# A change to a kernel

A Trainium2 kernel in raw Bass. Each change is traced through the code before it is run; then its result is given, and at the end why.

## The inputs

From the reference program:

~~~python
D_MODEL = 2048
BATCH = 1
SEQ = 256
DEPTH = 1
MEM_LEN = 256
EPS = 1e-6
GN_EPS = 1e-5
ROPE_THETA = 10000.0
HEAD_DIM = 64
ATT_Q_HEADS = 16
ATT_KV_HEADS = 2
ATT_WIDTH = ATT_Q_HEADS * HEAD_DIM
WINDOW = 128
BLOCK = 128
RET_HEADS = 4
RET_HEAD_DIM = 256
RET_WIDTH = RET_HEADS * RET_HEAD_DIM
RET_CHUNK = 128
MIX_WIDTH = ATT_WIDTH + RET_WIDTH
ATT_KV_WIDTH = ATT_KV_HEADS * HEAD_DIM
IN_COLS = ATT_WIDTH + 2 * ATT_KV_WIDTH + 4 * RET_WIDTH
XATT_HEADS = 4
XATT_HEAD_DIM = 128
XATT_WIDTH = XATT_HEADS * XATT_HEAD_DIM
PEER_HEADS = 8
PEER_N_KEYS = 128
PEER_N_EXPERTS = PEER_N_KEYS * PEER_N_KEYS
PEER_QUERY_DIM = 256
PEER_HALF_DIM = PEER_QUERY_DIM // 2
PEER_TOPK = 16
PEER_TOKEN_BLOCK = 128
kernel_name = "hymba_swa_retnet_peer_hybrid"
_drawn_inputs = setup_inputs
def setup_inputs(seed: int = 0) -> dict:
    key = jax.random.key(seed)
    ks = jax.random.split(key, 24)
    nrm = jax.random.normal
    f32 = jnp.float32
    def gain(k, n):
        return 1.0 + 0.02 * nrm(k, (DEPTH, n), f32)
    x = nrm(ks[0], (BATCH, SEQ, D_MODEL), f32)
    mem = nrm(ks[1], (BATCH, MEM_LEN, D_MODEL), f32)
    offsets = jax.random.randint(ks[2], (BATCH, 1), 0, 4096, dtype=jnp.int32)
    positions = offsets + jnp.arange(SEQ, dtype=jnp.int32)[None, :]
    return {
        "x": x,
        "mem": mem,
        "positions": positions,
        "mix_norm_gain": gain(ks[3], D_MODEL),
        "w_in": nrm(ks[4], (DEPTH, D_MODEL, IN_COLS), f32) * D_MODEL ** -0.5,
        "att_sinks": nrm(ks[5], (DEPTH, ATT_Q_HEADS), f32),
        "att_out_gain": gain(ks[6], ATT_WIDTH),
        "ret_out_gain": gain(ks[7], RET_WIDTH),
        "w_out": nrm(ks[8], (DEPTH, MIX_WIDTH, D_MODEL), f32) * MIX_WIDTH ** -0.5,
        "cross_norm_gain": gain(ks[9], D_MODEL),
        "mem_norm_gain": gain(ks[10], D_MODEL),
        "w_xq": nrm(ks[11], (DEPTH, D_MODEL, XATT_WIDTH), f32) * D_MODEL ** -0.5,
        "w_xk": nrm(ks[12], (DEPTH, D_MODEL, XATT_WIDTH), f32) * D_MODEL ** -0.5,
        "w_xv": nrm(ks[13], (DEPTH, D_MODEL, XATT_WIDTH), f32) * D_MODEL ** -0.5,
        "w_xo": nrm(ks[14], (DEPTH, XATT_WIDTH, D_MODEL), f32) * XATT_WIDTH ** -0.5,
        "ffn_norm_gain": gain(ks[15], D_MODEL),
        "w_peer_q": nrm(ks[16], (DEPTH, D_MODEL, PEER_HEADS * PEER_QUERY_DIM), f32) * D_MODEL ** -0.5,
        "peer_sub_keys": nrm(ks[17], (DEPTH, PEER_HEADS, 2, PEER_N_KEYS, PEER_HALF_DIM), f32) * PEER_HALF_DIM ** -0.5,
        "peer_u": nrm(ks[18], (DEPTH, PEER_N_EXPERTS, D_MODEL), f32) * D_MODEL ** -0.5,
        "peer_v": nrm(ks[19], (DEPTH, PEER_N_EXPERTS, D_MODEL), f32) * (PEER_HEADS * PEER_TOPK) ** -0.5,
        "final_norm_gain": 1.0 + 0.02 * nrm(ks[20], (D_MODEL,), f32),
    }
def setup_inputs(seed=0):
    import zlib
    import numpy as np
    out = dict(_drawn_inputs(seed))
    spreads = {}
    factors = {'att_sinks': 8.0,
     'att_out_gain': 4.74,
     'ret_out_gain': 8.0,
     'cross_norm_gain': 8.0,
     'mem_norm_gain': 8.0,
     'ffn_norm_gain': 52.975,
     'final_norm_gain': 8.286}
    for name, (base, spread) in spreads.items():
        noise = np.random.default_rng([zlib.crc32(name.encode()), seed]).standard_normal(out[name].shape)
        drawn = base * np.exp(spread * noise) if base else spread * noise
        out[name] = __import__('jax').numpy.asarray(drawn.astype(out[name].dtype))
    for name, factor in factors.items():
        out[name] = (out[name] * factor).astype(out[name].dtype)
    return out
~~~

## The kernel

This version passes the check below. Parts that the changes do not touch are left out, as marked.

~~~python
from contextlib import ExitStack
import concourse.bass as bass
from concourse import mybir
F32 = mybir.dt.float32
F32R = mybir.dt.float32r
BF16 = mybir.dt.bfloat16
I32 = mybir.dt.int32
U32 = mybir.dt.uint32
ALU = mybir.AluOpType
ACT = mybir.ActivationFunctionType
AX = mybir.AxisListType.X
P = 128
T = 256
TB = T // P
D = 2048
DC = D // P
EPS = 1e-6
GN_EPS = 1e-5
HD, QH, KVH = 64, 16, 2
RH, RD = 4, 256
XH, XD = 4, 128
PH, NK, TOPK = 8, 128, 16
# ... lines 23 to 25 left out
IN_COLS = 5376
PW = 1024
RAW = 4
SPL = 3
BODY = 12
IN_TILES = [(0, 512), (512, 512), (1024, 256)] + [(QR + 512 * n, 512) for n in range(8)]
W_IN = 0
W_XK = W_IN + DC * IN_COLS // PW
W_OUT = W_XK + 8
W_XQ = W_OUT + 32
W_XV = W_XQ + 8
W_XO = W_XV + 8
W_PQ = W_XO + 8
FRONT = W_PQ + 32
U0 = FRONT
# ... lines 41 to 47 left out
N_XV = N_XQ + 1
N_XO = N_XV + 4
N_PQ = N_XO + 4
A_X, A_MEM, A_Y, A_X1, A_MEM2, A_O, A_X2, A_NORMED = 0, 8, 16, 24, 32, 40, 44, 52
# ... lines 52 to 63 left out
Y_AT = TB * IN_COLS
# ... lines 65 to 84 left out
GAIN_AT = IOTA_AT - 5 * DC
ONES_AT = SMALL_AT + 64
DIAG_AT = ONES_AT + P
RB_AT = DIAG_AT + T
BN_AT = RB_AT + T
assert BN_AT + 64 <= GAIN_AT
# ... lines 91 to 103 stand in the diff
A_SS, A_VAR, A_ROOT, A_R = 40, 72, 104, 136
R_VAR, R_ROOT, R_R = 168, 176, 184
MX, ES, SD, RV = 192, 200, 208, 216
# ... lines 107 to 113 left out
def hymba_layer(nc, x, mem, x_t, mem_t, pos, gain_cols, last_gain_d, w_front, w_u, w_v, sub_keys, sinks,
                ident_d, iota_d, mask_d, decay_d, zx_d, inv_d, x2_dram, out):
    ctx = ExitStack()
    with ctx:
        def sb(name, shape, dt=F32):
# ... lines 119 to 124 stand in the diff
        wlo = sb("wlo", [P, SPL, PW], F32R)
        iota = sb("iota", [P, P], BF16)
        stats = sb("stats", [P, 240])
        of_u = ExitStack()
        i1_table = of_u.enter_context(nc.sbuf_tensor("i1_table", [P, T], F32))
        hot2_row = of_u.enter_context(nc.sbuf_tensor("hot2_row", [P, 2, P], BF16))
        hot1_rows = of_u.enter_context(nc.sbuf_tensor("hot1_rows", [P, 2, 2, 3, P], BF16))
        of_u.close()
# ... lines 133 to 135 left out
        first = ExitStack()
        xh = first.enter_context(nc.sbuf_tensor("xh", [P, DC, T], F32R))
        xl = first.enter_context(nc.sbuf_tensor("xl", [P, DC, T], F32R))
        first.close()
        x2_back = sb("x2_back", [P, TB, D])
# ... lines 141 to 146 stand in the diff
            for d in dims:
                n *= d
            v = big[:, off:off + n]
            if len(dims) == 2:
                v = v.rearrange("p (a b) -> p a b", a=dims[0])
            if len(dims) == 3:
                v = v.rearrange("p (a b c) -> p a b c", a=dims[0], b=dims[1])
            if len(dims) == 4:
                v = v.rearrange("p (a b c d) -> p a b c d", a=dims[0], b=dims[1], c=dims[2])
            return v
# ... lines 157 to 159 left out
        Y = at(Y_AT, TB, D)
# ... lines 161 to 183 left out
        GAIN = at(GAIN_AT, 5, DC)
        ONES = at(ONES_AT, P)
        DIAG = at(DIAG_AT, TB, P)
        RB = at(RB_AT, T)
        BN = at(BN_AT, TB * RH, 6)
        MV = at(BN_AT + 48, TB * RH, 2)
        TMP = at(TMP_AT, DC, T)
        FINAL = at(0, TB, D)
        X1 = at(X1_AT, TB, D)
# ... lines 193 to 198 left out
        S = at(S_AT, TB * PH, 2 * NK)
# ... lines 200 to 202 left out
        lo_done = sem("lo_done")
        lo_v_done = sem("lo_v_done")
        used = sem("used")
# ... lines 206 to 212 left out
        diag_ready, rb_ready, rb_out, rescaled = sem("diag_ready"), sem("rb_ready"), sem("rb_out"), sem("rescaled")
        xT_ready, xh_ready, xl_ready = sem("xT_ready"), sem("xh_ready"), sem("xl_ready")
        angles, sincos = sem("angles"), sem("sincos")
        tile_out = sem("tile_out")
# ... lines 217 to 234 left out
        y_out = [sem(f"y_out{i}") for i in range(2)]
        def act_source(first_count, m):
            if first_count == A_X:
# ... lines 238 to 248 stand in the diff
            def load(n0, j, source, split=lo_done):
                sp.wait_ge(split, n0 + (j - RAW + 1))
                sp.dma_start(raw[:, j % RAW, :], source).then_inc(raw_in[j % RAW], 16)
# ... lines 252 to 277 left out
            for tb in range(TB):
                for half in (0, 1):
                    sp.wait_ge(y_out[half], tb + 1)
                    cols = slice(half * 1024, (half + 1) * 1024)
                    sp.dma_start(out[0, tb * P:(tb + 1) * P, cols], x2_back[:, tb, cols]).then_inc(out_done, 16)
            sp.wait_ge(out_done, 64)
        @block.gpsimd
        def _(pool):
            def rest_of(n0, j):
                pool.wait_ge(hi_done, n0 + (j + 1))
                nc.gpsimd.tensor_tensor(wlo[:, j % SPL, :], raw[:, j % RAW, :], whi[:, j % SPL, :],
                                        ALU.subtract).then_inc(lo_done, 1)
# ... lines 290 to 299 left out
        def _(act):
            steps = [0]
            act.dma_start(GAIN, gain_cols.rearrange("p (a b) -> p a b", a=5)).then_inc(gain_in, 16)
            for q in range(4):
                act.dma_start(XT[:, 4 * q:4 * q + 4, :], x_t[:, 4 * q:4 * q + 4, :]).then_inc(xT_in[q], 16)
            def load_rows(k):
                tb, cols = k // 2, slice(k % 2 * 1024, (k % 2 + 1) * 1024)
                act.dma_start(Y[:, tb, cols], x[0, tb * P:(tb + 1) * P, cols]).then_inc(x_in[tb], 16)
            def load_memory_rows(k):
                tb, cols = k // 2, slice(k % 2 * 1024, (k % 2 + 1) * 1024)
                act.dma_start(at(MEM_AT, TB, D)[:, tb, cols], mem[0, tb * P:(tb + 1) * P, cols]).then_inc(mem_in[tb], 16)
            def load_ident(_):
                act.dma_start(ident, ident_d).then_inc(ident_in, 16)
            def square_sum(src, col, unread):
                steps[0] += 1
                nc.scalar.activation(unread, src, ACT.Square, accum_out=stats[:, SS + col:SS + col + 1]).then_inc(squares, 1)
                act.wait_ge(squares, steps[0])
            def root(n, var, to, cols):
                act.wait_ge(var_ready, n)
                nc.scalar.activation(stats[:, to:to + cols], stats[:, var:var + cols], ACT.Sqrt).then_inc(root_ready, 1)
            def high(j, n0=0):
                act.wait_ge(raw_in[j % RAW], (n0 + (j // RAW * RAW + RAW)) * (16 // RAW))
                if not (isinstance(n0, int) and n0 + j < SPL):
                    act.wait_ge(used, n0 + (j - SPL + 1))
                nc.scalar.activation(whi[:, j % SPL, :], raw[:, j % RAW, :], ACT.Copy).then_inc(hi_done, 1)
            def split_high(v, b):
# ... lines 326 to 343 stand in the diff
            def exps(b):
                act.wait_ge(exp_in, b + 1)
                n, k = BATCH[b][3] - BATCH[b][2], BATCH[b][4]
                nc.scalar.activation(PR[:, 0:n * k], PR[:, 0:n * k], ACT.Exp)
                nc.scalar.activation(stats[:, ES:ES + n], stats[:, SD:SD + n], ACT.Exp).then_inc(exp_out, 1)
            def square_x(tb):
                act.wait_ge(x_in[tb], 32)
                square_sum(Y[:, tb, :], N_X + tb, at(QAT_AT, D))
            def square_mem(tb):
                act.wait_ge(mem_in[tb], 32)
                square_sum(at(MEM_AT, TB, D)[:, tb, :], N_MEM + tb, at(QAT_AT, D))
            def square_x1(tb):
                act.wait_ge(tile_out, N_OUT)
# ... lines 357 to 363 stand in the diff
            def load_memory(h):
                act.wait_ge(o_out, len(BATCH))
                act.dma_start(MEMT[:, 8 * h:8 * h + 8, :], mem_t[:, 8 * h:8 * h + 8, :]).then_inc(memT_in[h], 16)
            def gates(tb):
                act.wait_ge(tile_out, N_IN)
# ... lines 369 to 372 left out
            def load_keys(_):
                act.wait_ge(tile_out, N_OUT)
                act.dma_start(SK, sub_keys.rearrange("p (a b) -> p a b", a=HP)).then_inc(keys_in, 16)
            def cross_exps(_):
                act.wait_ge(x_max, 1)
                for h in range(XH):
                    for tb in range(TB):
                        k = h * TB + tb
                        ins = nc.scalar.activation(PX[:, k, :], ps[:, 4 + h, tb * T:(tb + 1) * T], ACT.Exp,
                                                   bias=stats[:, NM + k:NM + k + 1], scale=stats[:, SC + tb:SC + tb + 1],
                                                   accum_out=stats[:, SM + k:SM + k + 1])
                ins.then_inc(x_exp, 1)
            def store_x2(tb):
                act.wait_ge(tile_out, N_XO)
                act.dma_start(x2_dram[tb * P:(tb + 1) * P, :], X1[:, tb, :]).then_inc(x2_out, 16)
# ... lines 388 to 394 stand in the diff
                  "root_att": lambda _: root(3, A_VAR, A_ROOT, 32), "root_ret": lambda _: root(4, R_VAR, R_ROOT, 8),
                  "root_x1": lambda _: root(5, VAR + N_X1, ROOT + N_X1, 2),
                  "root_x2": lambda _: root(6, VAR + N_X2, ROOT + N_X2, 2),
# ... lines 398 to 400 left out
            for j in range(U0):
# ... lines 402 to 438 left out
            def high_v(n0, j):
                act.wait_ge(raw_in[j % RAW], (n0 + (j // RAW * RAW + RAW + V0 // RAW * RAW)) * (16 // RAW))
                act.wait_ge(used, n0 + (V0 + j - SPL + 1))
                nc.scalar.activation(whi[:, (V0 + j) % SPL, :], raw[:, j % RAW, :], ACT.Copy).then_inc(hi_done, 1)
            def gated_high(k0, k):
                nc.scalar.activation(gate_hi[:, k % 2, :], W[:, k0 + k, :], ACT.Copy).then_inc(ghi_done, 1)
# ... lines 445 to 451 left out
            act.wait_ge(used, V0)
# ... lines 453 to 484 left out
            for tb in range(TB):
                act.wait_ge(last_r, tb + 1)
                act.wait_ge(gained_right, tb + 1)
                nc.scalar.activation(x2_back[:, tb, 1024:D], FINAL[:, tb, 1024:D], ACT.Copy,
                                     scale=stats[:, R + N_LAST + tb:R + N_LAST + tb + 1]).then_inc(y_out[1], 1)
        @block.vector
        def _(dve):
            n = [0]
            def step(ins):
                n[0] += 1
                ins.then_inc(dve_step, 1)
                dve.wait_ge(dve_step, n[0])
            def inverse_root(count, var, rt, to, cols, ready=None):
# ... lines 498 to 502 left out
                step(nc.vector.tensor_scalar(t, t, -0.5, 1.5, ALU.mult, ALU.add))
# ... lines 504 to 508 left out
            def variances(which):
                dve.wait_ge(squares, which + 2)
                nc.vector.tensor_scalar(stats[:, VAR + which:VAR + which + 2], stats[:, SS + which:SS + which + 2], 1.0 / D, EPS,
                                        ALU.mult, ALU.add).then_inc(var_ready, 1)
            def inverse_rms(count, which):
# ... lines 514 to 525 stand in the diff
                    ins = nc.vector.tensor_scalar(DIAG[:, tb, :], ident, stats[:, R + which + tb:R + which + tb + 1], None, ALU.mult)
# ... lines 527 to 533 stand in the diff
                split_low(A_X, b)
            variances(N_X)
            inverse_rms(1, N_X)
            dve.wait_ge(const_in, 7 * 16)
            step(nc.vector.tensor_copy(iota[:, :], IOTA_F32))
# ... lines 539 to 542 left out
            for k, shift in ((0, 0.0), (1, 0.25)):
                step(nc.vector.tensor_scalar(TF[:, k, :], ANG[:, 2, :], 0.15915494309189535, shift, ALU.mult, ALU.add))
                step(nc.vector.tensor_copy(TURN[:, k, :], TF[:, k, :]))
                step(nc.vector.tensor_copy(TF[:, k, :], TURN[:, k, :]))
                step(nc.vector.scalar_tensor_tensor(ANG[:, k, :], TF[:, k, :], -C1, ANG[:, 2, :], ALU.mult, ALU.add))
# ... lines 548 to 557 left out
            def in_tile(t):
                c0, w = IN_TILES[t]
                dve.wait_ge(used, TILE_END[t])
# ... lines 561 to 563 left out
                ins.then_inc(tile_out, 1)
                dve.wait_ge(tile_out, 1 + t)
            ropes = [0]
            def rope(tb, c0, heads, half, tab):
# ... lines 568 to 577 left out
                nc.vector.tensor_tensor(x2, t[0], t[2], ALU.add).then_inc(roped, 1)
# ... lines 579 to 595 left out
            def softmax_in(b):
# ... lines 597 to 604 left out
                nc.vector.scalar_tensor_tensor(pr, src, HD ** -0.5, mask, ALU.mult, ALU.add).then_inc(scores_read, 1)
# ... lines 606 to 612 left out
                nc.vector.tensor_tensor(pr, pr, mx.unsqueeze(2).broadcast_to([P, m, w]), ALU.subtract).then_inc(exp_in, 1)
# ... lines 614 to 640 left out
            def inner_decay(r):
                dve.wait_ge(inner, r + 1)
                nc.vector.tensor_tensor(IT[:, r], ps[:, 6, 0:T].rearrange("p (a b) -> p a b", a=TB),
                                        DEC[:, r, :].unsqueeze(1).broadcast_to([P, TB, P]), ALU.mult).then_inc(inner_out, 1)
# ... lines 645 to 652 left out
            def cross_rows(r):
# ... lines 654 to 658 left out
                nc.vector.scalar_tensor_tensor(y, ps[:, 7, 0:RD], ZX[:, 1, r:r + 1], y, ALU.mult, ALU.add).then_inc(ret_cross, 1)
            SQA = at(GN_AT, 2, 1024)
            def att_variances(_):
# ... lines 662 to 667 left out
                nc.vector.tensor_scalar(stats[:, A_VAR:A_VAR + 32], stats[:, A_SS:A_SS + 32], 1.0 / HD, EPS,
                                        ALU.mult, ALU.add).then_inc(var_ready, 1)
# ... lines 670 to 684 left out
            def ret_norm(_):
                nc.vector.tensor_scalar(stats[:, R_VAR:R_VAR + 8], MV[:, :, 1], GN_EPS, None, ALU.add).then_inc(var_ready, 1)
                inverse_root(4, R_VAR, R_ROOT, R_R, 8)
                dve.wait_ge(gate_ready, TB)
                for r in range(RH):
                    cols = slice(1024 + r * RD, 1024 + (r + 1) * RD)
                    for tb in range(TB):
                        k = r * TB + tb
                        ins = nc.vector.tensor_scalar(Y[:, tb, cols], Y[:, tb, cols], MV[:, k, 0:1],
                                                      stats[:, R_R + k:R_R + k + 1], ALU.subtract, ALU.mult)
                    step(ins)
                    nc.vector.tensor_tensor(Y[:, :, cols], Y[:, :, cols], H[:, :, GR + r * RD:GR + (r + 1) * RD],
                                            ALU.mult).then_inc(y_ready, 1)
            def memory_keys(_):
                dve.wait_ge(used, W_XK + 8)
                nc.vector.tensor_tensor(KX, ps[:, 2:6, 0:T], RB.unsqueeze(1).broadcast_to([P, XH, T]), ALU.mult).then_inc(tile_out, 1)
            do = {"tile": in_tile, "rope_a": rope_a, "qk": qk_copies, "sin": softmax_in, "ssum": softmax_sum,
                  "o": o_rows, "pt": p_copies, "rope_r": rope_r, "rc": r_copies, "dec": inner_decay, "kz": kz_rows,
# ... lines 703 to 709 stand in the diff
                dve.wait_ge(used, first + pieces * (t + 1))
                cols = slice(512 * t, 512 * t + 512)
                nc.vector.tensor_tensor(X1[:, :, cols], ps[:, banks:banks + 2, :], other[:, :, cols], ALU.add).then_inc(tile_out, 1)
# ... lines 713 to 716 left out
            for b in range(6):
                split_low(A_X1, b)
            out_tile(W_OUT, 3, 8, 2, XR)
            for b in (6, 7):
                split_low(A_X1, b)
# ... lines 722 to 729 left out
            dve.wait_ge(used, W_XQ + 8)
            nc.vector.tensor_copy(QXT[:, 0:2, :], ps[:, 0:2, 0:T])
            nc.vector.tensor_copy(QXT[:, 2:4, :], ps[:, 4:6, 0:T]).then_inc(tile_out, 1)
# ... lines 733 to 749 left out
            dve.wait_ge(used, W_XV + 8)
            for mb in range(TB):
                ins = nc.vector.tensor_scalar(VX[:, mb, :], ps[:, 2 + mb, :], stats[:, R + N_MEM + mb:R + N_MEM + mb + 1], None, ALU.mult)
            ins.then_inc(tile_out, 1)
            for h in range(XH):
                dve.wait_ge(xh_ready, A_O + h + 1)
                m = DC - XH + h
                nc.vector.tensor_tensor(xl[:, m, :], ps[:, h, 0:T], xh[:, m, :], ALU.subtract).then_inc(xl_ready, 1)
            out_tile(W_XO, 0, 2, 4, X1)
            out_tile(W_XO, 1, 2, 6, X1)
            split_low(A_X2, 0)
            split_low(A_X2, 1)
            out_tile(W_XO, 2, 2, 4, X1)
            for b in range(2, 6):
                split_low(A_X2, b)
            out_tile(W_XO, 3, 2, 6, X1)
            split_low(A_X2, 6)
            split_low(A_X2, 7)
            variances(N_X2)
            inverse_rms(6, N_X2)
            diagonal(N_X2)
            def query_tile(t):
                dve.wait_ge(used, W_PQ + 8 * t + 8)
# ... lines 773 to 791 stand in the diff
                nc.vector.tensor_scalar(S[:, tb * PH:(tb + 1) * PH, :],
                                        ps[:, 4:8, :].rearrange("p a (b c) -> p (a b) c", b=2),
                                        stats[:, R + N_X2 + tb:R + N_X2 + tb + 1], None, ALU.mult).then_inc(key_scores_out, 1)
# ... lines 795 to 805 left out
            ROWS = TB * PH
            GE = small(ROWS, TOPK)
            CH = small(2, ROWS * TOPK)
            v = small(ROWS, 2, TOPK)
            ix = small(ROWS, 2, TOPK).bitcast(U32)
# ... lines 811 to 814 left out
            for r0 in range(0, ROWS, 2):
                pair = (r0, r0 + 1)
# ... lines 817 to 828 left out
                for r in pair:
                    ins = nc.vector.tensor_tensor(cand[:, r - r0, :].rearrange("p (a b) -> p a b", a=TOPK),
                                                  v[:, r, 0, :].unsqueeze(2).broadcast_to([P, TOPK, TOPK]),
                                                  v[:, r, 1, :].unsqueeze(1).broadcast_to([P, TOPK, TOPK]), ALU.add)
                step(ins)
                for half in (slice(0, 8), slice(8, 16)):
                    for r in pair:
                        ins = nc.vector.max(GE[:, r, half], cand[:, r - r0, :])
                    step(ins)
                    for r in pair:
                        ins = nc.vector.max_index(where[:, r, half], GE[:, r, half], cand[:, r - r0, :])
                    step(ins)
                    if half.start == 0:
                        for r in pair:
                            ins = nc.vector.match_replace(cand[:, r - r0, :], GE[:, r, half], cand[:, r - r0, :], LOW)
                        step(ins)
# ... lines 845 to 864 stand in the diff
            nc.vector.tensor_tensor(GE, GE, top1.unsqueeze(2).broadcast_to([P, 16, TOPK]), ALU.mult).then_inc(gates_ready, 1)
            dve.wait_ge(table_T, 1)
            nc.vector.tensor_copy(i1_table[:, :], ps[:, 3, 0:T])
            part, rest = at(TK_AT, 2 * T)[:, 0:T // 2].bitcast(BF16), at(TK_AT + T, T)
            step(nc.vector.tensor_copy(rest, ps[:, 5, 0:T]))
            for k in range(3):
                step(nc.vector.tensor_copy(part, rest))
                ins = nc.vector.tensor_copy(parts_table[:, k, :], part)
                if k < 2:
                    ins = nc.vector.tensor_tensor(rest, rest, part, ALU.subtract)
# ... lines 875 to 883 left out
            def hot_i2(g):
                nc.vector.tensor_tensor(hot2_row[:, :, :], iota[:, :].unsqueeze(1).broadcast_to([P, 2, P]),
                                        i2_table[:, bass.ds(g * 2, 2)].unsqueeze(2).broadcast_to([P, 2, P]),
                                        ALU.is_equal).then_inc(hot2, 1)
# ... lines 888 to 915 left out
            def v_step(n0, k0, j, split=True):
                if split:
                    dve.wait_ge(hi_done, n0 + (V0 + j + 1))
                    s = (V0 + j) % SPL
                    nc.vector.tensor_tensor(wlo[:, s, :], raw[:, j % RAW, :], whi[:, s, :], ALU.subtract).then_inc(lo_v_done, 1)
                if j % 2 == 0:
                    dve.wait_ge(ghi_done, k0 + (j // 2 + 1))
                    nc.vector.tensor_tensor(gate_lo[:, j // 2 % 2, :], W[:, k0 + j // 2, :],
                                            gate_hi[:, j // 2 % 2, :], ALU.subtract).then_inc(glo_done, 1)
# ... lines 925 to 938 left out
            def residual(tb):
                dve.wait_ge(rows_done, tb + 1)
                for half in range(2):
                    cols = slice(half * 1024, (half + 1) * 1024)
                    b = 4 * tb + 2 * half
                    nc.vector.tensor_tensor(x2_back[:, tb, cols], ps[:, b:b + 2, :].rearrange("p a b -> p (a b)"),
                                            x2_back[:, tb, cols], ALU.add).then_inc(x3_ready, 1)
# ... lines 946 to 948 left out
            def last_variance(tb):
# ... lines 950 to 953 left out
                nc.vector.tensor_scalar(v, v, 1.0 / D, EPS, ALU.mult, ALU.add).then_inc(var_ready, 1)
# ... lines 955 to 968 left out
        def _(pe):
# ... lines 970 to 978 left out
            def three(out_ap, sh, sl, mh, ml, start, stop):
                nc.tensor.matmul(out_ap, sh, mh, start=start, stop=False)
                nc.tensor.matmul(out_ap, sh, ml, start=False, stop=False)
                return nc.tensor.matmul(out_ap, sl, mh, start=False, stop=stop)
            def rows_piece(n, c0, width, last_chunk, banks, at_chunk=0):
                pe.wait_ge(lo_done, n + 1)
                s = n % SPL
                for tb in range(TB):
                    for c in range(PW // width):
                        m = c0 + c
                        t = slice(tb * P, (tb + 1) * P)
                        cols = slice(c * width, (c + 1) * width)
# ... lines 991 to 1009 stand in the diff
                    pe.wait_ge(roped_a, 4)
                    for k in range(KVH):
                        for tb in range(TB):
                            nc.tensor.transpose(ps[:, 6, (k * TB + tb) * P:(k * TB + tb + 1) * P],
                                                at(P_AT + (tb * KVH + k) * P, P), ident)
                else:
                    pe.wait_ge(qk_copied, 1)
                    pe.wait_ge(rb_out, 1)
# ... lines 1018 to 1023 left out
            def head_scores(b):
# ... lines 1025 to 1028 left out
                for h in range(h0, h1):
                    lo = h % 2 * HD
# ... lines 1031 to 1067 left out
            def r_inner(r):
# ... lines 1069 to 1078 left out
            def r_state(r):
                pe.wait_ge(kz_ready, r + 1)
                pe.wait_ge(tile_out, 9)
# ... lines 1082 to 1087 left out
            def r_out(r):
# ... lines 1089 to 1091 left out
                    nc.tensor.matmul(ps[:, 6, tb * RD:(tb + 1) * RD], IT[:, r, tb, :], H[:, tb, VR + r * RD:VR + (r + 1) * RD],
                                     start=True, stop=True)
                for dc in range(2):
# ... lines 1095 to 1101 stand in the diff
                    pe.wait_ge(tile_out, t - 1)
                per = PW // w
                for j in range(DC // per):
                    if t == 0:
                        pe.wait_ge(xl_ready, A_X + j + 1)
                    rows_piece(n, j * per, w, DC - 1, 2 * (t % 2))
# ... lines 1108 to 1110 left out
            assert n == W_XK
            do["ro"](RH - 1)
            pe.wait_ge(tile_out, 10)
            pe.wait_ge(r_copied, RH)
            for j in range(8):
                pe.wait_ge(xl_ready, A_MEM + j + 1)
# ... lines 1117 to 1120 left out
            pe.wait_ge(tile_out, N_IN)
            for t in range(4):
                if t == 1:
                    pe.wait_ge(tile_out, N_XK)
                if t >= 2:
                    pe.wait_ge(tile_out, N_XK + t - 1)
# ... lines 1127 to 1129 left out
                for j in range(8):
                    if t == 0:
                        pe.wait_ge(xl_ready, A_Y + j + 1)
# ... lines 1133 to 1140 left out
            pe.wait_ge(xl_ready, A_X1 + 6)
            for j in range(8):
                pe.wait_ge(xl_ready, A_X1 + j + 1)
# ... lines 1144 to 1147 left out
            for j in range(8):
                pe.wait_ge(xl_ready, A_MEM2 + j + 1)
                rows_piece(W_XV + j, 2 * j, 512, DC - 1, 2)
                if j == 0:
                    pe.wait_ge(tile_out, N_XQ)
# ... lines 1153 to 1165 left out
            pe.wait_ge(tile_out, N_XV)
# ... lines 1167 to 1172 left out
            pe.wait_ge(x_pT_out, XH)
            for t in range(4):
                if t >= 2:
                    pe.wait_ge(tile_out, N_XV + t - 1)
                for j in range(2):
                    if t == 0:
                        pe.wait_ge(xl_ready, A_O + 2 * j + 2)
                    n = 2 * t + j
                    rows_piece(W_XO + n, 2 * j, 512, XH - 1, 4 + 2 * (t % 2), DC - XH)
                    for b in {3: (0, 1), 5: (2, 3), 6: (4, 5)}.get(n, ()):
                        free = A_O + b + 1 if b < 4 else A_X2 + b - 3
                        transpose_pair(A_X2, b, X1, [(tile_out, N_XV + 1 + b // 2), (xl_ready, free)])
            pe.wait_ge(tile_out, N_XV + 3)
            pe.wait_ge(xl_ready, A_X2 + 6)
            for t in range(4):
                if t == 1:
                    pe.wait_ge(xl_ready, A_NORMED)
                if t >= 2:
                    pe.wait_ge(tile_out, N_XO + t - 1)
# ... lines 1192 to 1206 stand in the diff
                                           QPT[:, hp, tb * P:(tb + 1) * P], SK[:, hp, :], start=True, stop=True)
                ins.then_inc(key_scores, 1)
            def u_piece(i, j):
                if j % 2 == 0 and not (isinstance(i, int) and i == 0 and j < 2 * ACT_BANKS):
                    pe.wait_ge(act_taken, i * CHUNKS_PER_BODY + (j // 2 - ACT_BANKS + 1))
                pe.wait_ge(lo_done, i * BODY + (U0 + j + 1))
                s = j % SPL
                for c in range(8):
                    m = j % 2 * 8 + c
                    cols = slice(c * P, (c + 1) * P)
                    ins = three(ps[:, j // 2 % ACT_BANKS, 0:T], whi[:, s, cols], wlo[:, s, cols], xh[:, m, :], xl[:, m, :],
                                m == 0, m == DC - 1)
                ins.then_inc(used, 1)
# ... lines 1220 to 1227 left out
                                               hot2_row[:, m, :], start=part == 0, stop=part == 2)
                ins.then_inc(gate_mat, 1)
            pe.wait_ge(tile_out, N_PQ - 1)
# ... lines 1231 to 1237 stand in the diff
                    key_products(0)
                if j == 5:
                    pe.wait_ge(key_scores_out, 1)
# ... lines 1241 to 1246 left out
            CH = at(TK_AT + 256, 2, T)
# ... lines 1248 to 1275 left out
            def v_products(s, g, half, tb, first=False, last=False):
                for c in range(2):
                    t = slice(tb * P, (tb + 1) * P)
                    cols = slice(c * 512, (c + 1) * 512)
# ... lines 1280 to 1282 left out
            def v_piece(n0, k0, j, first=False):
# ... lines 1284 to 1293 left out
                ins.then_inc(used, 1)
# ... lines 1295 to 1318 left out
for _b in range(7):
# ... lines 1320 to 1322 left out
for _r, _at in enumerate((_half(8, 1), _half(9, 0), _half(9, 1), _half(10, 0))):
# ... lines 1324 to 1326 left out
def _act(n, *steps):
    ACT_POINTS.setdefault(n, []).extend(steps)
for _b in range(8):
    _act(_b // 2, ("x", _b))
for _b in range(4):
# ... lines 1332 to 1336 left out
for _b in range(6):
# ... lines 1338 to 1341 left out
for _b in range(8):
# ... lines 1343 to 1350 left out
for _b in range(6):
    _act(W_XQ - 8 + _b + 3, ("x1", _b))
_act(W_XQ + 4, ("x1", 6), ("x1", 7), ("mem2", 0), ("mem2", 1))
_act(W_XQ + 5, ("square_x1", 0), ("mem2", 2), ("load_keys", 0))
_act(W_XQ + 6, ("square_x1", 1), ("mem2", 3))
_act(W_XQ + 7, ("mem2", 4))
_act(W_XQ + 8, ("root_x1", 0), ("mem2", 5))
_act(W_XQ + 9, ("mem2", 6))
_act(W_XQ + 10, ("mem2", 7))
_act(W_XV + 5, ("cross_exps", 0))
_act(W_XO + 2, ("o", 0), ("o", 1), ("o", 2), ("o", 3))
_act(W_XO + 6, ("x2", 0), ("x2", 1))
_act(W_PQ, ("x2", 2), ("x2", 3))
_act(W_PQ + 1, ("x2", 4), ("x2", 5))
_act(W_PQ + 4, ("x2", 6), ("x2", 7))
_act(W_PQ + 5, ("square_x2", 0), ("store_x2", 0))
# ... lines 1367 to 1374 stand in the diff
        DVE_ORDER.append(("ssum", _b))
    if _b:
        DVE_ORDER.append(("o", _b - 1))
    if _b < 6:
        DVE_ORDER.append(("pt", _b))
    if _b < 5:
        DVE_ORDER.append(("sin", _b + 1))
    if _b in (1, 3):
        DVE_ORDER.append(("tile", 4 + _b // 2))
    if _b in (2, 4):
        DVE_ORDER.append(("rope_r", _b // 4))
    if _b == 5:
# ... lines 1387 to 1451 left out
~~~

## The check

Each version is built for the chip and then run in the instruction-level simulator with its race detector on. The run must end, and the outputs must be finite and agree with the reference within bounds. A version can fail by a data race, a semaphore race, a deadlock, NaN or inf, wrong values, a read of memory that it has not written, or a refusal by the build. The simulator fills memory that was never written with NaN and refuses most reads of bytes that still belong to an earlier tile.

## Change 1, to the kernel above

~~~diff
--- before.py
+++ after.py
@@ -91,13 +91,16 @@
 MEMT_AT = QAT_AT
 MEM_AT = QRT_AT
 assert MEMT_AT + DC * T <= KX_AT
-X1_AT, QXT_AT, TMP_AT = 0, 8192, 8192
+X1_AT, QXT_AT, TMP_AT = 0, 8192, 4096
+ZH_AT, ZL_AT = Y_AT, Y_AT + DC * T
 XR_AT = QRT_AT
 PX_AT, PXT_AT = 4096, 6144
+NORM_STEPS = 4
 C_FREE = 76
 QPT_AT = C_FREE * T
 SK_AT = QPT_AT + HP * T
 S_AT = SK_AT + HP * P
+assert ZL_AT + DC * T <= QPT_AT and ZH_AT >= QXT_AT + XH * T and TMP_AT + DC * T <= ZH_AT
 TK_AT = S_AT + TB * HP * P
 SS, VAR, ROOT, R = 0, 10, 20, 30
 N_X, N_MEM, N_X1, N_X2, N_LAST = 0, 2, 4, 6, 8
@@ -119,6 +122,11 @@
             return ctx.enter_context(nc.sbuf_tensor(name, shape, dt))
         def sem(name):
             return ctx.enter_context(nc.semaphore(name))
+        in_big = ExitStack()
+        in_big.enter_context(nc.sbuf_tensor("below_z", [P, ZH_AT], F32))
+        zh = in_big.enter_context(nc.sbuf_tensor("zh", [P, DC, T], F32R))
+        zl = in_big.enter_context(nc.sbuf_tensor("zl", [P, DC, T], F32R))
+        in_big.close()
         big = sb("big", [P, BIG])
         raw = sb("raw", [P, RAW, PW])
         whi = sb("whi", [P, SPL, PW], F32R)
@@ -141,6 +149,7 @@
         last_gain = sb("last_gain", [P, D])
         ps = ctx.enter_context(nc.psum_tensor("ps", [P, 8, 512], F32))
         i2_table = ps[:, 3, T:2 * T]
+        x2_inverse = ps[:, 2, 0:T]
         parts_table = ps[:, 6:8, :].rearrange("p a b -> p (a b)")[:, 0:3 * T].rearrange("p (a b) -> p a b", a=3)
         def at(off, *dims):
             n = 1
@@ -238,11 +247,9 @@
                 return XT[:, m, :]
             if first_count in (A_MEM, A_MEM2):
                 return MEMT[:, m, :]
-            if first_count == A_NORMED:
-                return TMP[:, m, :]
             return ps[:, pair_bank(first_count, m // 2), m % 2 * T:(m % 2 + 1) * T]
         gain_of = {A_X: 0, A_MEM: 1, A_MEM2: 1, A_Y: 2, A_X1: 3, A_X2: 4}
-        freed_by = {A_MEM: W_XK - 8, A_Y: W_XK, A_X1: W_XQ - 8, A_MEM2: W_XQ, A_X2: W_PQ - 8, A_NORMED: U0 - 8}
+        freed_by = {A_MEM: W_XK - 8, A_Y: W_XK, A_X1: W_XQ - 8, A_MEM2: W_XQ, A_NORMED: W_PQ - 1}
         block = ctx.enter_context(nc.Block())
         @block.sync
         def _(sp):
@@ -326,18 +333,21 @@
                 if v == A_X:
                     act.wait_ge(gain_in, 16)
                     act.wait_ge(xT_in[b // 2], 16)
-                else:
+                elif v != A_X2:
                     act.wait_ge(used, freed_by[v] + b + 1)
                 if v == A_MEM:
                     act.wait_ge(memT_in[b // 4], 16)
-                elif v == A_NORMED:
-                    act.wait_ge(rescaled, b + 1)
                 elif v in (A_Y, A_X1, A_X2):
                     act.wait_ge(xT_ready, {A_Y: T_Y, A_X1: T_X1, A_X2: T_X2}[v] + b + 1)
+                to = zh if v == A_X2 else xh
                 for m in (2 * b, 2 * b + 1):
-                    g = 1.0 if v == A_NORMED else GAIN[:, gain_of[v], m:m + 1]
-                    ins = nc.scalar.activation(xh[:, m, :], act_source(v, m), ACT.Copy, scale=g)
+                    ins = nc.scalar.activation(to[:, m, :], act_source(v, m), ACT.Copy, scale=GAIN[:, gain_of[v], m:m + 1])
                 ins.then_inc(xh_ready, 1)
+            def normed_high(q):
+                act.wait_ge(used, freed_by[A_NORMED] + 1)
+                act.wait_ge(rescaled, q + 1)
+                m = slice(q * DC // NORM_STEPS, (q + 1) * DC // NORM_STEPS)
+                nc.scalar.activation(xh[:, m, :], TMP[:, m, :], ACT.Copy).then_inc(xh_ready, 1)
             def split_heads(h):
                 act.wait_ge(x_oT, h + 1)
                 nc.scalar.activation(xh[:, DC - XH + h, :], ps[:, h, 0:T], ACT.Copy).then_inc(xh_ready, 1)
@@ -357,7 +367,7 @@
                 square_sum(X1[:, tb, :], N_X1 + tb, at(Y_AT, D))
             def square_x2(tb):
                 act.wait_ge(tile_out, N_XO)
-                square_sum(X1[:, tb, :], N_X2 + tb, at(Y_AT, D))
+                square_sum(X1[:, tb, :], N_X2 + tb, at(TMP_AT, D))
             def sines(_):
                 act.wait_ge(angles, 1)
                 nc.scalar.activation(CS, ANG[:, 0:2, :].rearrange("p a (b c) -> p a b c", b=TB), ACT.Sin).then_inc(sincos, 1)
@@ -388,7 +398,7 @@
             do = {"x": lambda b: split_high(A_X, b), "mem": lambda b: split_high(A_MEM, b),
                   "y": lambda b: split_high(A_Y, b), "x1": lambda b: split_high(A_X1, b),
                   "mem2": lambda b: split_high(A_MEM2, b), "x2": lambda b: split_high(A_X2, b),
-                  "normed": lambda b: split_high(A_NORMED, b), "o": split_heads, "exp": exps,
+                  "normed": normed_high, "o": split_heads, "exp": exps,
                   "square_x": square_x, "square_mem": square_mem, "square_x1": square_x1, "square_x2": square_x2,
                   "root_x": lambda _: root(1, VAR + N_X, ROOT + N_X, 2),
                   "root_mem": lambda _: root(2, VAR + N_MEM, ROOT + N_MEM, 2),
@@ -514,12 +524,10 @@
                 inverse_root(count, VAR + which, ROOT + which, R + which, 2)
             def split_low(v, b):
                 dve.wait_ge(xh_ready, v + b + 1)
+                hi, lo = (zh, zl) if v == A_X2 else (xh, xl)
                 for m in (2 * b, 2 * b + 1):
-                    if v == A_NORMED:
-                        ins = nc.vector.tensor_tensor(xl[:, m, :], TMP[:, m, :], xh[:, m, :], ALU.subtract)
-                    else:
-                        ins = nc.vector.scalar_tensor_tensor(xl[:, m, :], act_source(v, m), GAIN[:, gain_of[v], m:m + 1],
-                                                             xh[:, m, :], ALU.mult, ALU.subtract)
+                    ins = nc.vector.scalar_tensor_tensor(lo[:, m, :], act_source(v, m), GAIN[:, gain_of[v], m:m + 1],
+                                                         hi[:, m, :], ALU.mult, ALU.subtract)
                 ins.then_inc(xl_ready, 1)
             def diagonal(which):
                 for tb in range(TB):
@@ -527,7 +535,7 @@
                 ins.then_inc(diag_ready, 1)
             def inverse_by_token(count, bank):
                 dve.wait_ge(rb_ready, count)
-                nc.vector.tensor_copy(RB, ps[:, bank, 0:T]).then_inc(rb_out, 1)
+                nc.vector.tensor_copy(RB, bank).then_inc(rb_out, 1)
                 dve.wait_ge(rb_out, count)
             dve.wait_ge(gain_in, 16)
             for b in range(8):
@@ -703,7 +711,7 @@
                   "st": state_copy, "cross": cross_rows, "att": att_variances, "att_norm": att_norm,
                   "moments": ret_moments, "ret_norm": ret_norm, "keys": memory_keys,
                   "mem": lambda b: split_low(A_MEM, b), "y": lambda b: split_low(A_Y, b),
-                  "rb": lambda _: inverse_by_token(1, 7)}
+                  "rb": lambda _: inverse_by_token(1, ps[:, 7, 0:T])}
             for what, k in DVE_ORDER:
                 do[what](k)
             def out_tile(first, t, pieces, banks, other):
@@ -773,19 +781,31 @@
                 b = 2 * (t % 2)
                 nc.vector.tensor_copy(QPT[:, 4 * t:4 * t + 2, :], ps[:, b:b + 2, 0:T])
                 nc.vector.tensor_copy(QPT[:, 4 * t + 2:4 * t + 4, :], ps[:, b + 4:b + 6, 0:T]).then_inc(tile_out, 1)
+            def quarter(q):
+                return slice(q * DC // NORM_STEPS, (q + 1) * DC // NORM_STEPS)
+            def joined(q):
+                step(nc.vector.tensor_tensor(TMP[:, quarter(q), :], zh[:, quarter(q), :], zl[:, quarter(q), :], ALU.add))
+            def normed(q):
+                m = quarter(q)
+                nc.vector.tensor_tensor(TMP[:, m, :], TMP[:, m, :], x2_inverse.unsqueeze(1).broadcast_to([P, DC // NORM_STEPS, T]),
+                                        ALU.mult).then_inc(rescaled, 1)
+            def normed_low(q):
+                dve.wait_ge(xh_ready, A_NORMED + q + 1)
+                m = quarter(q)
+                nc.vector.tensor_tensor(xl[:, m, :], TMP[:, m, :], xh[:, m, :], ALU.subtract).then_inc(xl_ready, 1)
+            joined(0)
             query_tile(0)
-            inverse_by_token(2, 0)
+            for q in range(1, NORM_STEPS):
+                joined(q)
             query_tile(1)
+            dve.wait_ge(rb_ready, 2)
+            for q in range(NORM_STEPS):
+                normed(q)
+            normed_low(0)
+            normed_low(1)
+            normed_low(2)
             query_tile(2)
-            for b in range(8):
-                pair = slice(2 * b, 2 * b + 2)
-                dve.wait_ge(used, U0 - 8 + b + 1)
-                step(nc.vector.tensor_tensor(TMP[:, pair, :], xh[:, pair, :], xl[:, pair, :], ALU.add))
-                nc.vector.tensor_tensor(TMP[:, pair, :], TMP[:, pair, :], RB.unsqueeze(1).broadcast_to([P, 2, T]),
-                                        ALU.mult).then_inc(rescaled, 1)
-                if b:
-                    split_low(A_NORMED, b - 1)
-            split_low(A_NORMED, 7)
+            normed_low(3)
             query_tile(3)
             for tb in range(TB):
                 dve.wait_ge(key_scores, tb + 1)
@@ -845,20 +865,25 @@
             top1 = stats[:, TOP:TOP + 16]
             step(nc.vector.tensor_copy(top1.unsqueeze(2), GE[:, :, 0:1]))
             nc.vector.tensor_tensor(GE, GE, top1.unsqueeze(2).broadcast_to([P, 16, TOPK]), ALU.subtract).then_inc(top_ready, 1)
-            oh = at(QPT_AT, ROWS * TOPK, TOPK)
-            ixf = at(QPT_AT + ROWS * TOPK * TOPK, ROWS, 2, TOPK)
-            ab = at(QPT_AT + ROWS * TOPK * TOPK + 512, ROWS * TOPK).bitcast(U32)
-            abf = at(QPT_AT + ROWS * TOPK * TOPK + 768, 2, ROWS * TOPK)
+            ixf = at(QPT_AT, ROWS, 2, TOPK)
+            ab = at(QPT_AT + 512, 2, ROWS * TOPK).bitcast(U32)
+            abf = ps[:, 3, :].rearrange("p (a b) -> p a b", a=2)
+            oh = ps[:, 4:8, :].rearrange("p a (b c) -> p (a b) c", c=TOPK)
             flat = where.rearrange("p a b -> p (a b)")
-            step(nc.vector.tensor_copy(ixf, ix))
-            for p, amount, op in ((0, 4, ALU.logical_shift_right), (1, 15, ALU.bitwise_and)):
-                step(nc.vector.tensor_scalar(ab, flat, amount, None, op))
-                step(nc.vector.tensor_copy(abf[:, p, :], ab))
-                step(nc.vector.tensor_tensor(oh, iota[:, 0:TOPK].unsqueeze(1).broadcast_to([P, ROWS * TOPK, TOPK]),
-                                             abf[:, p, :].unsqueeze(2).broadcast_to([P, ROWS * TOPK, TOPK]), ALU.is_equal))
-                oh4 = oh.rearrange("p (r s) k -> p r s k", r=ROWS)
-                step(nc.vector.tensor_tensor(oh4, oh4, ixf[:, :, p, :].unsqueeze(2).broadcast_to([P, ROWS, TOPK, TOPK]), ALU.mult))
-                step(nc.vector.reduce_sum(CH[:, p, :], oh, AX))
+            nc.vector.tensor_copy(ixf, ix)
+            nc.vector.tensor_scalar(ab[:, 0, :], flat, 4, None, ALU.logical_shift_right)
+            step(nc.vector.tensor_scalar(ab[:, 1, :], flat, 15, None, ALU.bitwise_and))
+            step(nc.vector.tensor_copy(abf, ab))
+            slots = P
+            for p in range(2):
+                for h in range(2):
+                    some = slice(h * slots, (h + 1) * slots)
+                    step(nc.vector.tensor_tensor(oh, iota[:, 0:TOPK].unsqueeze(1).broadcast_to([P, slots, TOPK]),
+                                                 abf[:, p, some].unsqueeze(2).broadcast_to([P, slots, TOPK]), ALU.is_equal))
+                    oh4 = oh.rearrange("p (r s) k -> p r s k", s=TOPK)
+                    keys = ixf[:, h * PH:(h + 1) * PH, p, :].unsqueeze(2).broadcast_to([P, PH, TOPK, TOPK])
+                    step(nc.vector.tensor_tensor(oh4, oh4, keys, ALU.mult))
+                    step(nc.vector.reduce_sum(CH[:, p, some], oh, AX))
             dve.wait_ge(top_exp, 1)
             step(nc.vector.reduce_sum(top1, GE, AX))
             step(nc.vector.reciprocal(top1, top1))
@@ -991,19 +1016,19 @@
                         ins = three(ps[:, banks + tb, 0:width], xh[:, at_chunk + m, t], xl[:, at_chunk + m, t],
                                     whi[:, s, cols], wlo[:, s, cols], m == 0, m == last_chunk)
                 ins.then_inc(used, 1)
-            def cols_piece(n, c0, last_chunk, banks):
+            def cols_piece(n, c0, last_chunk, banks, hi=xh, lo=xl):
                 pe.wait_ge(lo_done, n + 1)
                 s = n % SPL
                 for c in range(2):
                     for b in range(4):
                         m = c0 + c
                         cols = slice(c * 512 + b * P, c * 512 + (b + 1) * P)
-                        ins = three(ps[:, banks[b], 0:T], whi[:, s, cols], wlo[:, s, cols], xh[:, m, :], xl[:, m, :],
+                        ins = three(ps[:, banks[b], 0:T], whi[:, s, cols], wlo[:, s, cols], hi[:, m, :], lo[:, m, :],
                                     m == 0, m == last_chunk)
                 ins.then_inc(used, 1)
             def inverse_by_token(count, bank):
                 pe.wait_ge(diag_ready, count)
-                nc.tensor.matmul(ps[:, bank, 0:T], ONES, DIAG.rearrange("p a b -> p (a b)"), start=True, stop=True).then_inc(rb_ready, 1)
+                nc.tensor.matmul(bank, ONES, DIAG.rearrange("p a b -> p (a b)"), start=True, stop=True).then_inc(rb_ready, 1)
             def qk_transposes(g):
                 if g == 0:
                     pe.wait_ge(ident_in, 16)
@@ -1095,7 +1120,7 @@
                     ins = nc.tensor.matmul(ps[:, 7, 0:RD], QRT[:, r, dc, P:T], ST[:, r % 2, dc, :], start=dc == 0, stop=dc == 1)
                 ins.then_inc(ret_o, 1)
             do = {"qk": qk_transposes, "s": head_scores, "pt": p_transposes, "o": head_outputs, "rt": r_transposes,
-                  "ri": r_inner, "rs": r_state, "ro": r_out, "rb": lambda _: inverse_by_token(1, 7)}
+                  "ri": r_inner, "rs": r_state, "ro": r_out, "rb": lambda _: inverse_by_token(1, ps[:, 7, 0:T])}
             n = W_IN
             for t, (c0, w) in enumerate(IN_TILES):
                 if t >= 2:
@@ -1192,15 +1217,15 @@
                 for j in range(8):
                     if t == 0:
                         pe.wait_ge(xl_ready, A_X2 + j + 1)
-                    cols_piece(W_PQ + 8 * t + j, 2 * j, DC - 1, (2, 3, 6, 7) if t % 2 else (0, 1, 4, 5))
+                    cols_piece(W_PQ + 8 * t + j, 2 * j, DC - 1, (2, 3, 6, 7) if t % 2 else (0, 1, 4, 5), zh, zl)
                     if t == 0 and j == 1:
                         for b in (6, 7):
                             transpose_pair(A_X2, b, X1, [(tile_out, N_XO), (xl_ready, A_X2 + b - 3)])
-                    if t == 1 and j == 6:
-                        pe.wait_ge(tile_out, N_XO + 1)
-                        inverse_by_token(2, 0)
-                if t == 1:
-                    pe.wait_ge(rb_out, 2)
+                    if t == 2 and j == 1:
+                        pe.wait_ge(tile_out, N_XO + 2)
+                        inverse_by_token(2, x2_inverse)
+                if t == 2:
+                    pe.wait_ge(rescaled, NORM_STEPS)
             def key_products(tb):
                 for hp in range(HP):
                     ins = nc.tensor.matmul(ps[:, 4 + hp // 4, hp % 4 * NK:(hp % 4 + 1) * NK],
@@ -1231,7 +1256,7 @@
             pe.wait_ge(keys_in, 16)
             for j in range(BODY):
                 if j < 2:
-                    pe.wait_ge(xl_ready, A_NORMED + 4 * j + 4)
+                    pe.wait_ge(xl_ready, A_NORMED + NORM_STEPS // 2 * (j + 1))
                 u_piece(0, j)
                 if j == 2:
                     pe.wait_ge(tile_out, N_PQ)
@@ -1367,8 +1392,8 @@
 _act(W_PQ + 6, ("square_x2", 1))
 _act(W_PQ + 7, ("root_x2", 0))
 _act(W_PQ + 8, ("store_x2", 1))
-for _b in range(8):
-    _act(U0 - 8 + min(_b + 4, 10), ("normed", _b))
+for _q, _at in enumerate((22, 23, 24, 25)):
+    _act(W_PQ + _at, ("normed", _q))
 DVE_ORDER = [("tile", 0), ("tile", 1), ("tile", 2), ("rb", 0), ("rope_a", 0), ("qk", 0), ("tile", 3), ("qk", 1), ("sin", 0)]
 for _b in range(7):
     if _b < 6:
~~~

### Trace

1. The hunks in order.
- Constants: TMP_AT moves from 8192 to 4096; ZH_AT, ZL_AT and NORM_STEPS = 4 appear.
- `zh` and `zl`, F32R [P, 16, 256], are laid under `big`.
- `x2_inverse` is PSUM bank 2, columns 0:256.
- `act_source` and `freed_by` change; the `used` wait for A_X2 goes.
- `split_high` targets `zh` for A_X2; `normed_high(q)` is new; `square_x2` scratch moves to TMP_AT.
- `split_low` uses `zh`/`zl` for A_X2; `inverse_by_token` takes an AP.
- Vector gets `joined`, `normed` and `normed_low` in a new order.
- Top-k lookup moves `oh` to banks 4-7 and `abf` to bank 3.
- PE: `cols_piece` operands, the inverse at t == 2, j == 1, and waits on `rescaled` and `xl_ready`.
- ACT points are W_PQ+22..25.

2. Layout. Y_AT = 2·5376 = 10752. `zh` is 10752..14848, `zl` is 14848..18944, and QPT_AT = 76·256 = 19456. QXT ends at 9216 and TMP covers 4096..8192, so every assert holds. `below_z` takes 10752·4 = 43008 bytes, the stack closes, and `big` is the next allocation. Thus `zh` starts at `big` offset 10752 and nothing grows.

3. Does a live tensor lie under `zh`/`zl` when x2 splits start at W_XO+6? The first waits for `xT_ready` at T_X2+1, raised by PE transposes of X1 that need `tile_out` N_XV+1. By then A_Y transposes, W_OUT reads of XR, the A_MEM2 splits and the cross-attention products have been issued and passed in PE order. `square_x1` wrote Y_AT on ACT and waited for `squares`. MEMT's last readers, the A_MEM2 splits, precede W_XV products. The exact offsets of KX and the small area are not printed, but KX's readers are finished too, while GAIN, ONES and DIAG were already required to survive this phase.

4. TMP at 4096 overlaps PX and PXT (4096, 6144). `square_x2` writes 4096..6144 after `tile_out` N_XO, beyond all cross attention. `joined(0)` writes 4096..5120 after `variances(N_X2)`, whose wait is `squares` >= 8, so both square scratches are complete. X1 at 0..4096 is untouched while `store_x2` reads it.

5. Does `joined` read `zl` before the same engine finished it? Between `split_low(A_X2, 7)` and `joined(0)` stands `inverse_rms(6, N_X2)`, whose stepped root work waits on completed Vector instructions. The Trainium skill calls VectorE strict FIFO, and it wants a semaphore for a read after write; that step supplies one behind the splits. ACT's `zh` writes were awaited through `xh_ready` in each `split_low`.

6. The removed wait was `used` >= W_PQ-8+b+1 for A_X2, which guarded `xh` against W_XO readers. The splits now write `zh`, so no such reader exists. The `xh`/`xl` guard is now in `normed_high`: `used` >= W_PQ-1+1 = W_PQ, meaning every W_XO piece is complete. W_PQ pieces read `zh, zl`. `normed_low(q)` writes `xl` after `xh_ready` 53+q, which carries that order.

7. Semaphore counts. A_X2 = 44 plus 8 gives A_NORMED = 52. Four increments reach 56 on `xh_ready` and `xl_ready`. PE waits at U j=0 for 52+2 = 54, quarters 0 and 1, chunks 0..7; at j=1 for 56, chunks 8..15. `u_piece` reads m = 0..7 and then 8..15, a match.

8. Bank 2. Query tiles 0 and 2 use 0,1,4,5; tiles 1 and 3 use 2,3,6,7. After piece W_PQ+17 PE waits for `tile_out` N_XO+2, so `query_tile(1)` has read bank 2. It then writes the inverse and raises `rb_ready` to 2. `normed(0..3)` reads bank 2 while PE writes 0,1,4,5. Before t=3 PE waits for `rescaled` >= 4, so the last read has finished. The A_X2 transposes 6 and 7 were consumed before t=1 by `xl_ready` 52.

9. Can these waits close a cycle? `normed_high(0)` at 22 needs `rescaled` 1, which needs PE past piece 17. ACT has already issued highs through at least 21, and high(21) needs only `used` W_PQ+19. Vector reaches `normed` without ACT's help after `query_tile(1)`, whose `used` is W_PQ+16. Middle: `normed_high(2)` at 24; high(23) needs W_PQ+21, which PE provides before its t=2 end wait. Last: `normed_high(3)` at 25 follows high(24), needing W_PQ+22; PE is free. `query_tile(2)` follows `normed_low(2)`, and PE needs N_XO+3 only before U. PE piece 24 needs N_XO+2, already met. `query_tile(3)` needs `used` U0, which needs no further `xl`. The chain drains.

10. TMP hazards. `normed(q)` overwrites a stepped `joined(q)`. ACT reads after `rescaled` q+1, in FIFO order. `normed_low(q)` reads TMP after `xh_ready`, which follows that rescale's completion. `rb_out` now stays at 1, and the printed PE wait for 2 is gone.

11. Lookup operands. `abf` and `oh` are F32. The compare reads iota (SBUF) and `abf` (PSUM); the multiply reads `oh` (PSUM) and `ixf` (SBUF). The Trainium skill's PSUM page allows one PSUM tensor input for VectorE and 4-byte writes, so both are legal. `oh` is 4·512 = 2048 = 128·16. For h=0 slots 0..127 pair with rows 0..7; h=1 takes 128..255 and rows 8..15. p=0 uses the shifted value, p=1 the masked one. `keys` is [P,8,16,16], matching `oh4`.

12. Are the un-stepped `ixf` and `ab[:,0]` writes covered? The third instruction is stepped behind both on a FIFO engine. `ixf` ends at QPT_AT+512, where `ab` begins and takes 512 more; QPT's readers finished before key scores arrived.

13. Does PE use banks 3-7 during the lookup? ACT_BANKS is not printed. Six chunks per body must keep the bank sequence `j // 2 % ACT_BANKS`, and body 0 runs key products in 4-7 beside it, so 3 or fewer fits; six would already hit banks 4 and 5. Table transposes into 3 and 5 need CH and GE; the last reduce into CH comes after every `abf` and `oh` read. Their wait is not printed, but it has to follow CH.

14. Bank 2 in U: first written at j=4, after the `tile_out` N_PQ wait at j=2, hence after `query_tile(3)`. Later chunk outputs over TMP and `zh` follow `used` from U pieces, which follow `xl_ready` 56.

15. No fault was met. The riskiest new access is the Vector read of the inverse in bank 2 against query tile 3; `pe.wait_ge(rescaled, NORM_STEPS)` at the end of t == 2 closes it. The residual doubt is the unprinted bank count and table waits. The forecast is a pass.

Verdict before the run: it passes the check (chance of passing: 88 in 100).

### Result

The version passed the check. It also gave the right result on a Trainium2 chip.

## Why change 1 passed

A near version failed with a data race:

~~~text
PsumBankConflict: PSUM bank conflict (core 0): PE WRITE(ps) and the earlier DVE READ(ps) both use PSUM bank 0, partitions 0-31, and nothing orders them: the earlier instruction is DVE instruction #380 and engine PE is only synchronized with DVE instructions through #375.
Prior Instruction I-2604 : DVE TensorTensor out=[dt.float32@big_set+5120:[[32768, 128], [1, 1024]]] in=[dt.float32@big_set+5120:[[32768, 128], [1, 1024]], dt.float32@ps_set+256:[[4096, 128], [0, 4], [1, 256]]] op=AluOpType.mult  update:S[rescaled]++1
[cut]
~~~

From that version to this one:

~~~diff
--- before.py
+++ after.py
@@ -150,5 +150,5 @@
         ps = ctx.enter_context(nc.psum_tensor("ps", [P, 8, 512], F32))
         i2_table = ps[:, 3, T:2 * T]
-        x2_inverse = ps[:, 0, T:2 * T]
+        x2_inverse = ps[:, 2, 0:T]
         parts_table = ps[:, 6:8, :].rearrange("p a b -> p (a b)")[:, 0:3 * T].rearrange("p (a b) -> p a b", a=3)
         def at(off, *dims):
@@ -798,10 +798,8 @@
             for q in range(1, NORM_STEPS):
                 joined(q)
+            query_tile(1)
             dve.wait_ge(rb_ready, 2)
-            normed(0)
-            normed(1)
-            query_tile(1)
-            normed(2)
-            normed(3)
+            for q in range(NORM_STEPS):
+                normed(q)
             normed_low(0)
             normed_low(1)
@@ -1224,7 +1222,9 @@
                         for b in (6, 7):
                             transpose_pair(A_X2, b, X1, [(tile_out, N_XO), (xl_ready, A_X2 + b - 3)])
-                    if t == 1 and j == 6:
-                        pe.wait_ge(tile_out, N_XO + 1)
+                    if t == 2 and j == 1:
+                        pe.wait_ge(tile_out, N_XO + 2)
                         inverse_by_token(2, x2_inverse)
+                if t == 2:
+                    pe.wait_ge(rescaled, NORM_STEPS)
             def key_products(tb):
                 for hp in range(HP):
@@ -1393,5 +1393,5 @@
 _act(W_PQ + 7, ("root_x2", 0))
 _act(W_PQ + 8, ("store_x2", 1))
-for _q, _at in enumerate((20, 22, 24, 26)):
+for _q, _at in enumerate((22, 23, 24, 25)):
     _act(W_PQ + _at, ("normed", _q))
 DVE_ORDER = [("tile", 0), ("tile", 1), ("tile", 2), ("rb", 0), ("rope_a", 0), ("qk", 0), ("tile", 3), ("qk", 1), ("sin", 0)]
~~~

The new inverse row lives in `x2_inverse = ps[:, 2, 0:T]`, and query tile 3 writes bank 2 again. Before `t == 3` the `tile_out` wait asks only for N_XO + 2. `query_tile(1)` raises that count, and Vector runs it before the four `normed` reads, so it covers none of them. The line that does is `pe.wait_ge(rescaled, NORM_STEPS)`: four increments, one per completed read. On the other side, `pe.wait_ge(tile_out, N_XO + 2)` lets PE write the inverse only after tile 1 has been copied out. Tile 2 uses banks 0, 1, 4, 5 meanwhile.

The near version held the row in `ps[:, 0, T:2 * T]`, with no PE wait on `rescaled`. Its message names a Vector read at ps+256, output at big+5120 = 4096 + 1024, so `normed(1)`. The PE write is query tile 2, whose wait N_XO + 1 is met by `query_tile(0)`, ahead of that read. The numbers in the message agree: after the last copy of `query_tile(0)`, #375, come three `joined` adds, `normed(0)` and `normed(1)`, #380. Its columns 0:256 differ from the row's 256:512, yet bank and partitions 0-31 are shared. The rule that decides it, in the message and in the Trainium skill's PSUM page, is order by bank and quadrant, not by column.

The trace in hindsight. The forecast was right. Step 8 decided it: tile 1's release before the inverse is written, then `rescaled` >= 4 before tile 3. Step 9 supports it by showing that the added wait closes no cycle. Step 3 rested on left-out offsets for the KX, MEMT and small areas. Step 9 rested on the unprinted placing of the ACT points among the highs. Steps 13 and 14 rested on the unprinted ACT_BANKS, the table waits and the place of the later chunk outputs; "it has to follow CH" is a guess. The simulator run settles these doubts for the checker, and the right result on the chip agrees with it.

To carry over. When a row that Vector reads moves into a PSUM bank that matmul tiles reuse, find the semaphore wait that puts the last read before the next PE write to that bank, whatever the columns. A tile count raised by an earlier Vector instruction does not cover the read.
